# A change to a kernel

A Trainium2 kernel in raw Bass. Each change is traced through the code before it is run; then its result is given, and at the end why.

## The inputs

From the reference program:

~~~python
D_MODEL = 1024
BATCH = 1
SEQ = 256
DEPTH = 1
N_MIXERS = 4
CHUNK = 64
CONV_K = 5
PLE_DIM = 256
GDN_QK_HEADS = 8
GDN_V_HEADS = 16
GDN_HEAD_DIM = 128
GDN_KEY_WIDTH = GDN_QK_HEADS * GDN_HEAD_DIM
GDN_VAL_WIDTH = GDN_V_HEADS * GDN_HEAD_DIM
GDN_CONV_CH = 2 * GDN_KEY_WIDTH + GDN_VAL_WIDTH
GDN_IN = GDN_CONV_CH + GDN_VAL_WIDTH + 4 * GDN_V_HEADS
M2_D_INNER = 2 * D_MODEL
M2_HEAD_DIM = 64
M2_HEADS = M2_D_INNER // M2_HEAD_DIM
M2_GROUPS = 4
M2_HEADS_PER_GROUP = M2_HEADS // M2_GROUPS
M2_STATE = 128
M2_CONV_CH = M2_D_INNER + 2 * M2_GROUPS * M2_STATE
M2_IN = M2_D_INNER + M2_CONV_CH + 2 * M2_HEADS
HG_EXPAND = 128
HG_HEADS = D_MODEL // HG_EXPAND
HG_WIDTH = HG_HEADS * HG_EXPAND
HG_IN = 5 * HG_WIDTH
GLA_HEADS = 4
GLA_KEY_WIDTH = D_MODEL // 2
GLA_VAL_WIDTH = D_MODEL
GLA_K = GLA_KEY_WIDTH // GLA_HEADS
GLA_V = GLA_VAL_WIDTH // GLA_HEADS
GLA_GATE_RANK = 16
GLA_GATE_TEMP = 16.0
GLA_IN = 2 * GLA_KEY_WIDTH + 2 * GLA_VAL_WIDTH + 2 * GLA_GATE_RANK
def setup_inputs(seed=0):
    out = dict(first_inputs(seed))
    for name, value in second_inputs(seed + 1).items():
        if name != "x":
            out[name + "_2"] = value
    return out
def setup_inputs(seed=0):
    import zlib
    import numpy as np
    out = dict(_drawn_inputs(seed))
    spreads = {}
    factors = {'gdn_norm_w': 2.805,
     'moe_b_group': 8.0,
     'moe_b_router': 4.663,
     'e_norm_2': 2.729,
     'e_g_head_2': 4.725,
     'e_s_pool_2': 5.519,
     'o_norm_2': 3.845,
     'o_g_kv_2': 8.0,
     'o_g_q_2': 8.0,
     'o_g_k_2': 8.0}
    for name, (base, spread) in spreads.items():
        noise = np.random.default_rng([zlib.crc32(name.encode()), seed]).standard_normal(out[name].shape)
        drawn = base * np.exp(spread * noise) if base else spread * noise
        out[name] = jnp.asarray(drawn.astype(out[name].dtype))
    for name, factor in factors.items():
        out[name] = (out[name] * factor).astype(out[name].dtype)
    return out
~~~

## The kernel

This version passes the check below. Parts that the changes do not touch are left out, as marked.

~~~python
import numpy as np
import concourse.bass as bass
from concourse import mybir
F32 = mybir.dt.float32
ALU = mybir.AluOpType
ACT = mybir.ActivationFunctionType
AX, AXY = mybir.AxisListType.X, mybir.AxisListType.XY
P = 128
T = 256
NT = T // P
D = 1024
KT = D // P
UC = 256
QKH, VH, HD = 8, 16, 128
REP = VH // QKH
TAPS = 5
EXPERTS, TOPK, HID, GROUPS = 32, 2, 256, 4
EPG = EXPERTS // GROUPS
AH, AD = 4, 256
POOL_WINDOWS = (2, 4, 8, 16)
CH, CD = 16, 64
IH, IDIM = 4, 64
CAP = 32
GRP = 4
STEPS = EXPERTS // GRP
OUT_SLOTS = ((3, 0, 1, 2), (3, 0, 1, 2))
OUT_BANKS = (0, 1, 3, 4)
# ... lines 28 to 30 left out
ALPHA = 2.0 ** 0.25
BIG = 1e30
LEVELS = (1, 2, 4, 8, 16)
NSLOT = 18
TAKEN = -2.0 ** 126
ARENA = 27500
# ... lines 37 to 52 left out
        self.sem, self.base, self.step, self.n = sem, base, step, 0
    def up(self):
        self.n += self.step
        return self.sem, self.step
# ... lines 57 to 59 left out
    def last(self):
        assert self.base + self.n > 0
        return self.sem, self.base + self.n
class Signals:
    def __init__(self, nc):
        self.nc, self.idle, self.lent = nc, {}, []
    def of(self, engine, name, step=1):
        spare = self.idle.setdefault((engine, step), [])
        sem, base = spare.pop(0) if spare else (self.nc.alloc_semaphore(name), 0)
# ... lines 69 to 81 left out
    half = P // 2
# ... lines 83 to 108 left out
        "places": np.tile(np.arange(1, CAP + 1), (P, 1)),
# ... lines 110 to 122 left out
    at, out = 0, {}
# ... lines 124 to 127 left out
class Build:
    def __init__(self, nc, ins, out):
        self.nc, self.ins, self.out = nc, ins, out
        self.signals = Signals(nc)
        self.multiplied = [Signal(nc.alloc_semaphore(f"slot{s}_multiplied"), 0, 1) for s in range(NSLOT)]
        self.arrived = [Signal(nc.alloc_semaphore(f"slot{s}_arrived"), 0, 16) for s in range(NSLOT)]
        self.stored = Signal(nc.alloc_semaphore("output_stored"), 0, 16)
        self.ps = nc.alloc_psum_tensor("ps", [P, 8, 512], F32)
        self.slots = nc.alloc_sbuf_tensor("slots", [P, 6, KT, UC], F32)
        self.warm = nc.alloc_sbuf_tensor("warm", [P, 8], F32)
        self.spill = nc.alloc_sbuf_tensor("spill", [P, 1], mybir.dt.int32)
# ... lines 139 to 141 left out
        self.xt = nc.alloc_sbuf_tensor("xt", [P, KT, T], F32)
# ... lines 143 to 163 left out
    def bank(self, b, n=512, at=0):
        return self.ps[:, b, at:at + n]
    def four(self, b):
        return self.bank(b).rearrange("p (n j) -> p n j", n=4)
    def two(self, b, n=512):
        return self.bank(b, n).rearrange("p (n t) -> p n t", n=2)
    def col(self, k):
        return self.c["columns"][:, k:k + 1]
    def slot(self, s):
        if s < 6:
            return self.slots[:, s]
        if s < NSLOT - 2:
            at = ARENA - (NSLOT - 2 - s) * KT * UC
# ... lines 177 to 182 left out
        SP, filled = self.nc.sync, self.arrived[slot].n // 16
# ... lines 184 to 186 left out
    def project(self, lhs, units, halves, emptied=None, slots=(0, 1, 2, 3), base=0):
        M, groups, done = self.nc.tensor, 4 // halves, []
        for i in range(units // halves):
            cg = i % groups
# ... lines 191 to 204 left out
        M = self.nc.tensor
# ... lines 206 to 214 left out
    def turn_scalar(self, dst, ktiles, banks, turned, kept, scale=None):
        A, n = self.nc.scalar, len(banks)
# ... lines 217 to 225 left out
    def gdn(self):
        al, g, new = self.alloc, Place(), self.signals.of
# ... lines 228 to 261 left out
        g.dm, g.at = (al(n, M8) for n in ("dm", "at"))
# ... lines 263 to 268 left out
        g.step = ((0, 0), (1, 0), (1, 1), (0, 1))
        g.wab_in, g.gate_in, g.common, g.constants, self.x_in = (
            new("SP", n, 16) for n in ("wab_in", "gate_inputs_in", "common_in", "delta_constants_in", "x_in"))
# ... lines 272 to 303 left out
        SP, I = self.nc.sync, self.ins
# ... lines 305 to 358 left out
    def gdn_tensor(self, g):
        M, c, bank, ps = self.nc.tensor, self.c, self.bank, self.ps
        ident, hx, hq = c["ident"], g.halves, g.quarters
# ... lines 362 to 364 left out
        folded = lambda k, cc: self.xt[:, k, tile(cc)]
# ... lines 366 to 514 left out
        for half in range(2):
# ... lines 516 to 539 left out
        M.transpose(self.ps[0:64, 7, 0:P], g.cum[:, :, :, :].rearrange("p c w h -> p (c w h)"), ident).then_inc(
            *g.cum_turned.up())
        for part in range(2):
            project_half(1, 0, part)
        unit_sums(0)
        keys(0)
        for part in range(2):
# ... lines 547 to 553 stand in the diff
                level_y(h, 1)
            if step:
# ... lines 556 to 649 left out
        for cg in range(3):
            self.out_rest(0, cg, 0, 6)
        turn_out(QKH - 1)
        self.out_rest(0, 3, 0, 6)
        M.wait_ge(*self.y_made(2 * QKH))
# ... lines 655 to 670 stand in the diff
        M, s = self.nc.tensor, OUT_SLOTS[1][cg]
        if t == 0 and first == 0:
            M.wait_ge(*self.arrived[s](self.multiplied[s].n + 1))
        for k in range(first, end):
            q = M.matmul(self.out_bank(t, cg), self.yt[:, KT + k, t * P:(t + 1) * P], self.slots[:, s, k, :],
                         start=False, stop=(k == KT - 1), skip_group_check=True)
        if end == KT and t == 0:
            q.then_inc(*self.out_done.up())
        elif end == KT:
            q.then_inc(*self.multiplied[s].up())
    def gdn_scalar(self, g):
        A, bank, two, col, ps, hx = self.nc.scalar, self.bank, self.two, self.col, self.ps, g.halves
# ... lines 683 to 723 left out
        def cross(h):
# ... lines 725 to 727 left out
            for x in range(2):
                for a in range(2):
                    p, w = g.quarters[2 * x + a], a ^ x
                    src = bank(4, 256).rearrange("p (c z i) -> p c z i", c=2, z=4)[p, :, 2 * w:2 * w + 2]
                    q = A.activation(g.W[h % 3][p, :, 2 * w:2 * w + 2, 32 * (1 - a):32 * (2 - a)], src, ACT.Copy,
                                     scale=-1.0)
# ... lines 734 to 738 left out
        def scale_keys(h, n):
# ... lines 740 to 744 left out
            for v in range(REP):
                q = A.activation(g.kk[h % 2][:, n, v, :], g.ktm[:, cc, :], ACT.Copy,
                                 scale=g.rates[:, h, cc, 2 + w, v:v + 1])
            q.then_inc(*g.kk_made.up())
        def decay_state(h, n):
            cc, w = g.step[n]
            A.wait_ge(*g.s_kept(3 * h + n))
            for x in range(2):
                for v in range(REP):
                    q = A.activation(g.Sd[:, w ^ x, v, :], g.S[:, w ^ x, v, :], ACT.Copy,
                                     scale=g.eg[:, x, cc, w ^ x, 2 * h + v:2 * h + v + 1])
            q.then_inc(*g.s_decayed.up())
        def silu(h):
# ... lines 758 to 801 left out
        def keep_v(h):
            A.wait_ge(*g.v_turned(h + 1))
            A.wait_ge(*g.norms(h + 1))
            for cc in range(2):
                q = A.activation(g.vtm[h % 2][:, cc].rearrange("p v e -> p (v e)"), bank(2, 256, cc * 256), ACT.Copy,
                                 scale=g.invk[:, h, cc:cc + 1])
# ... lines 808 to 927 left out
    def gdn_vector(self, g):
        V, bank, ps, hx, c = self.nc.vector, self.bank, self.ps, g.halves, self.c
# ... lines 930 to 933 left out
        wide = lambda n: self.c[n].unsqueeze(1).to_broadcast([P, 2, 256])
# ... lines 935 to 1168 left out
    def moe(self):
        al, g, new = self.alloc, Place(), self.signals.of
        self.top = 0
# ... lines 1172 to 1178 stand in the diff
        g.e1, g.e2, g.o1, g.o2 = (al(n, [P, NT, EPG]) for n in ("e1", "e2", "o1", "o2"))
        g.place, g.rest = al("place", [P, NT, EXPERTS]), al("rest", [P, NT, EXPERTS])
        g.sb, g.sw = (al(n, [P, NT, GRP, CAP]) for n in ("sb", "sw"))
        g.xg = al("xg", [P, KT, P])
        g.sg, g.hm = (al(n, [P, HID]) for n in ("sg", "hm"))
        g.ht, g.swt = al("ht", [P, FT, P]), al("swt", [P, NT, P])
        g.og, g.cr = al("og", [P, D]), al("cr", [P, NT, 1])
        g.pt, g.lnf = al("pt", [P, 2, T]), al("lnf", [P, 2, 2, KT])
        assert self.top <= ARENA - (NSLOT - 8) * KT * UC
        spilled = g.xg[:, :, :].rearrange("p k s -> p (k s)").rearrange("p (z t n) -> p z t n", z=2, t=NT)
        g.sd, g.hd = spilled[:, 0], spilled[:, 1]
        g.hdt = g.og[:, 0:FT * T].rearrange("p (f t) -> p f t", f=FT)
# ... lines 1191 to 1216 stand in the diff
        self.moe_vector(g)
        self.nc.gpsimd.wait_ge(*g.spilled(2))
        self.nc.scalar.wait_ge(*g.spilled(2))
        self.nc.tensor.wait_ge(*g.spilled(2))
        self.nc.sync.wait_ge(*g.spilled(2))
# ... lines 1222 to 1230 left out
        self.moe_end_scalar(g)
        self.moe_end_vector(g)
        self.normed, self.p_embedded = g.normed, g.embedded
# ... lines 1234 to 1242 stand in the diff
        self.fill(RING[11], U_MOE + 11)
# ... lines 1244 to 1284 stand in the diff
                                 g.sb[:, t].rearrange("p e s -> p (e s)"), start=(t == 0), stop=(t == NT - 1),
                                 skip_group_check=True)
                if k % 4 == 3:
                    q.then_inc(*(g.gathered_a if k == 3 else g.gathered).up())
        def scatter(i):
            M.wait_ge(*g.og_a(i + 1))
            M.wait_ge(*g.og_v(i + 1))
# ... lines 1292 to 1295 left out
            q.then_inc(*g.scattered.up())
        def arrived(i, j):
            slots = [RING[(12 * i + 4 * j + e) % NSLOT] for e in range(GRP)]
            for s in slots:
                M.wait_ge(*self.arrived[s](self.multiplied[s].n + 1))
# ... lines 1301 to 1306 stand in the diff
                if half == 0:
                    M.wait_ge(*g.xg_a(i + 1))
                    M.wait_ge(*g.xg_v(i + 1))
# ... lines 1310 to 1340 left out
            for b in range(2):
# ... lines 1342 to 1349 left out
                if b == 0:
                    q.then_inc(*g.downed.up())
            g.down.append(self.multiplied[slots[GRP - 1]].last())
        scatter(STEPS - 1)
# ... lines 1354 to 1368 stand in the diff
                A.wait_ge(*g.hm_made(i))
            A.activation(g.sg[:, :], self.bank(2, HID), ACT.Silu).then_inc(*g.silu.up())
            A.wait_ge(*g.sw_turned(i + 1))
            A.activation(g.swt[:, :, :], self.bank(3, T).rearrange("p (t s) -> p t s", t=NT), ACT.Copy).then_inc(
                *g.swt_kept.up())
            if i + 1 < STEPS:
                A.wait_ge(*g.gathered_a(i + 2))
                A.activation(g.xg[:, 0:4], g.half(0), ACT.Copy).then_inc(*g.xg_a.up())
            A.wait_ge(*g.h_turned(i + 1))
            A.activation(g.ht[:, :, :], self.bank(3, 2 * P, 2 * P).rearrange("p (f s) -> p f s", f=2),
                         ACT.Copy).then_inc(*g.ht_kept.up())
            A.wait_ge(*g.downed(i + 1))
            if i > 0:
                A.wait_ge(*g.scattered(i))
# ... lines 1383 to 1396 stand in the diff
        A.wait_ge(*g.var_ln(n))
# ... lines 1398 to 1413 stand in the diff
        q.then_inc(*g.xt_kept_v.up())
    def norm_stats(self, g, t):
        V, st = self.nc.vector, g.stats
        for n in range(2):
# ... lines 1418 to 1432 stand in the diff
    def moe_vector(self, g):
        V, c, bank, m = self.nc.vector, self.c, self.bank, g.m
        NG = GROUPS + EXPERTS
        def v(q):
            q.then_inc(*g.step.up())
            V.wait_ge(*g.step.last())
        def first_of(o, x, mx, rank, n):
            v(V.tensor_tensor(o, x, mx.to_broadcast([P, NT, n]), ALU.is_equal))
            v(V.tensor_tensor(o, o, rank, ALU.mult))
# ... lines 1442 to 1519 stand in the diff
                V.wait_ge(*g.sw_turned(i))
            V.tensor_tensor(g.sw[:, :, :, :], g.sb[:, :, :, :], wide(g.combv[:, :, GRP * i:GRP * (i + 1)]),
# ... lines 1522 to 1527 stand in the diff
                V.wait_ge(*g.h_turned(i))
            V.tensor_tensor(g.hm[:, :], g.sg[:, :], bank(2, HID, HID), ALU.mult).then_inc(*g.hm_made.up())
            if i + 1 < STEPS:
                V.wait_ge(*g.gathered(i + 2))
                V.tensor_copy(g.xg[:, 4:8], g.half(1)).then_inc(*g.xg_v.up())
# ... lines 1533 to 1536 left out
    def spill_sync(self, g):
        SP = self.nc.sync
        SP.wait_ge(*g.scattered(STEPS))
        for i in range(EXPERTS):
            if i > 0:
                SP.wait_ge(*g.spill_downed(i))
            for z in range(3):
                unit = U_MOE + 12 * (i // GRP) + 4 * z + i % GRP
# ... lines 1545 to 1550 stand in the diff
                M.wait_ge(*g.spill_made(i))
            for t in range(NT):
# ... lines 1553 to 1563 left out
            for b in range(4):
                for f in range(FT):
                    q = M.matmul(bank(4 + b), g.hdt[:, f, (b // 2) * P:(b // 2 + 1) * P],
                                 g.wb[2][:, f * D + (b % 2) * 512:f * D + (b % 2 + 1) * 512], start=False,
                                 stop=True, skip_group_check=True)
# ... lines 1569 to 1574 stand in the diff
                A.wait_ge(*g.spill_made(i))
            for t in range(NT):
# ... lines 1577 to 1579 left out
            A.activation(g.hdt[:, :, :], self.bank(2).rearrange("p (f t) -> p f t", f=FT), ACT.Copy).then_inc(
                *g.spill_kept.up())
    def spill_vector(self, g):
        V = self.nc.vector
        for i in range(EXPERTS):
            if i > 0:
                V.wait_ge(*g.spill_made(i))
            V.tensor_copy(g.cr[:, :, :], g.rest[:, :, i:i + 1]).then_inc(*g.spill_share.up())
            V.wait_ge(*g.spill_share(i + 1))
            V.wait_ge(*g.spill_silu(i + 1))
            for t in range(NT):
                q = V.scalar_tensor_tensor(g.hd[:, t], self.bank(t, HID, HID), g.cr[:, t], g.sd[:, t],
                                           ALU.mult, ALU.mult)
# ... lines 1593 to 1599 stand in the diff
                for f in range(2):
                    q = M.matmul(self.bank(cg, UC, t * UC), g.pt[:, f, t * P:(t + 1) * P],
                                 wp[:, f, cg * UC:(cg + 1) * UC], start=(f == 0), stop=(f == 1),
                                 skip_group_check=True)
            if cg == 1:
                for t in range(NT):
                    self.norm_tensor(g, 1, t, (4 + 2 * t, 5 + 2 * t))
# ... lines 1607 to 1614 stand in the diff
            self.norm_scalar(g, 1, t)
        for t in range(NT):
            self.norm_kept_scalar(g, 1, t, 4 + 2 * t)
    def moe_end_vector(self, g):
        V = self.nc.vector
        V.wait_ge(*g.scattered(STEPS))
        V.wait_ge(g.spill_over.sem, 1)
        def add(t):
# ... lines 1623 to 1636 left out
    def embed(self):
        al, g, new = self.alloc, Place(), self.signals.of
# ... lines 1639 to 1642 left out
        SP, A, V = self.nc.sync, self.nc.scalar, self.nc.vector
# ... lines 1644 to 1648 left out
        SP = self.nc.sync
# ... lines 1650 to 1652 left out
        g.projected = self.project(self.xt, 4, 1, base=4)
    def embed_scalar(self, g):
        A = self.nc.scalar
        for cg in range(4):
# ... lines 1657 to 1660 left out
        V = self.nc.vector
        for cg in range(4):
# ... lines 1663 to 1671 left out
    def even(self):
        al, g, new = self.alloc, Place(), self.signals.of
# ... lines 1674 to 1678 left out
        g.feat, g.st = al("feat", [P, FEATS]), al("st", [P, 4])
# ... lines 1680 to 1692 left out
        g.loaded = new("SP", "even_inputs_in", 16)
# ... lines 1694 to 1712 left out
        SP, I = self.nc.sync, self.ins
# ... lines 1714 to 1731 left out
    def norm_rows_scalar(self, g, src, sq, width, eps):
        A, st = self.nc.scalar, g.st
# ... lines 1734 to 1741 left out
        M, c, bank = self.nc.tensor, self.c, self.bank
# ... lines 1743 to 1770 left out
        g.projected = self.project(self.xt, 4, 1)
# ... lines 1772 to 1833 left out
        M, done = self.nc.tensor, []
# ... lines 1835 to 1846 left out
        A, bank = self.nc.scalar, self.bank
# ... lines 1848 to 1867 left out
        for cg in range(4):
# ... lines 1869 to 1915 left out
        V, c, bank = self.nc.vector, self.c, self.bank
        def v(q):
            q.then_inc(*g.step.up())
            V.wait_ge(*g.step.last())
# ... lines 1920 to 2000 left out
    def odd(self):
        al, g, new = self.alloc, Place(), self.signals.of
# ... lines 2003 to 2005 left out
        g.wki, g.feat, g.rb, g.st = al("wki", [P, KT, 132]), al("feat", [P, FEATS]), al("rb", [BUCKETS, CH]), al("st", [P, 4])
# ... lines 2007 to 2022 left out
        g.loaded, g.bias_out, g.bias_in = (
            new("SP", n, 16) for n in ("odd_inputs_in", "bias_rows_stored", "bias_tiles_in"))
# ... lines 2025 to 2055 left out
        SP, I = self.nc.sync, self.ins
# ... lines 2057 to 2072 left out
    def odd_tensor(self, g):
        M, c, bank = self.nc.tensor, self.c, self.bank
# ... lines 2075 to 2104 left out
        for t in range(NT):
            S = (t + 1) * P
# ... lines 2107 to 2149 left out
        def logits(n):
            t, i = n // 4, n % 4
            S = (t + 1) * P
            if n == 0:
                M.wait_ge(*g.q_kept(4))
                M.wait_ge(*g.k_kept(4))
            else:
                M.wait_ge(*g.biased(n))
            for j in range(4):
                h = 4 * i + j
                r = slice(CD * (h % 2), CD * (h % 2) + CD)
                q = M.matmul(bank(h % 2, S, (j // 2) * S), g.qT[r, h // 2, t * P:(t + 1) * P],
                             g.kT[r, h // 2, 0:S], start=True, stop=True, skip_group_check=True)
            q.then_inc(*g.logits.up())
# ... lines 2164 to 2257 left out
    def odd_scalar(self, g):
        A, bank = self.nc.scalar, self.bank
# ... lines 2260 to 2273 left out
        for t in range(NT):
            S = (t + 1) * P
# ... lines 2276 to 2346 left out
        A.activation(qn, qn, ACT.Exp, scale=-0.5).then_inc(*g.q_exp.up())
# ... lines 2348 to 2360 left out
    def odd_vector(self, g):
        V, c, bank = self.nc.vector, self.c, self.bank
        def v(q):
            q.then_inc(*g.step.up())
            V.wait_ge(*g.step.last())
# ... lines 2366 to 2370 left out
        for t in range(NT):
            S = (t + 1) * P
# ... lines 2373 to 2470 left out
    def odd_gpsimd(self, g):
        G = self.nc.gpsimd
        G.wait_ge(*g.bias_in(2))
        for t in range(NT):
            S = (t + 1) * P
# ... lines 2476 to 2484 left out
    A = {}
# ... lines 2486 to 2496 left out
    wide = lambda w: w.reshape(2, P, D).transpose(1, 0, 2).reshape(P, KT, UC)
# ... lines 2498 to 2502 left out
    g0, e1 = 5 * D, 5 * D + 2 * AH
# ... lines 2504 to 2517 left out
    A["w_route"] = ktile(np.concatenate([I["moe_w_group"][0], I["moe_w_router"][0]], 1))
# ... lines 2519 to 2539 left out
    I = {k: np.asarray(v) for k, v in inputs.items()}
    A = layout(I)
    for k in KEEP:
        A[k] = I[k]
# ... lines 2544 to 2553 left out
    A = arrays_of(inputs)
# ... lines 2555 to 2559 left out
~~~

## The check

Each version is built for the chip and then run in the instruction-level simulator with its race detector on. The run must end, and the outputs must be finite and agree with the reference within bounds. A version can fail by a data race, a semaphore race, a deadlock, NaN or inf, wrong values, a read of memory that it has not written, or a refusal by the build. The simulator fills memory that was never written with NaN and refuses most reads of bytes that still belong to an earlier tile. The race detector takes semaphore waits and drains, with what follows from them, as order. Queue order serves between TensorE's matmuls and transposes, except in the row-tile case below; on another engine it does not order a compute instruction's write after an earlier compute instruction's read, whatever the distance. It also counts as data races, when nothing orders them, two engines on one PSUM bank and 32-partition quadrant, reads included; two matmuls from different row tiles of one tiling mode into one bank and quadrant; and two Pool instructions in which different Q7 cores both read or both write the same 16 partitions, the cores being counted from each operand's start partition. A wait on an engine's compute instruction covers its earlier compute instructions. Most reads of SBUF or PSUM bytes last written under another tensor's name are refused, padding included.

## Change 1, to the kernel above

~~~diff
--- before.py
+++ after.py
@@ -547,7 +547,8 @@
             project_half(1, 1, part)
         for part in range(2):
             project_half(0, 2, part)
-        self.out_free = [g.z_kept(2 * QKH - 1), g.z_kept(2 * QKH), g.y_kept(5 * QKH), g.w_crossed(QKH)]
+        self.out_free = [g.z_kept(2 * QKH - 1), g.z_kept(2 * QKH), g.y_kept(5 * QKH), g.w_crossed(QKH),
+                         g.s_kept(3 * QKH)]
         for h in range(QKH + 1):
             level, step, ahead, last = h < QKH, h > 0, h + 1 < QKH, h == QKH
             if level:
@@ -655,16 +656,18 @@
         for cg in range(4):
             self.out_rest(0, cg, 6, KT)
     def out_bank(self, t, cg):
-        return self.bank(OUT_BANKS[2 * t + cg // 2], UC, cg % 2 * UC)
+        return self.bank(5, UC) if (t, cg) == (1, 3) else self.bank(OUT_BANKS[2 * t + cg // 2], UC, cg % 2 * UC)
     def out_part(self, cg, part):
         M, s, t = self.nc.tensor, OUT_SLOTS[0][cg], part // 2
         if part == 0:
             M.wait_ge(*self.arrived[s](self.multiplied[s].n + 1))
         if part % 2 == 0 and cg % 2 == 0:
             M.wait_ge(*self.out_free[2 * t + cg // 2])
+        if (cg, part) == (3, 2):
+            M.wait_ge(*self.out_free[4])
         for k in range(4 * (part % 2), 4 * (part % 2) + 4):
             q = M.matmul(self.out_bank(t, cg), self.yt[:, k, t * P:(t + 1) * P], self.slots[:, s, k, :],
-                         start=(cg % 2 == 0 and k == 0), stop=False, skip_group_check=True)
+                         start=((cg % 2 == 0 or (t, cg) == (1, 3)) and k == 0), stop=False, skip_group_check=True)
         if part == 3:
             q.then_inc(*self.multiplied[s].up())
     def out_rest(self, t, cg, first, end):
@@ -1172,7 +1175,7 @@
         NG, FT = GROUPS + EXPERTS, HID // P
         g.rows = al("rows", [P, 2, D])
         g.wr, g.br = al("w_route", [P, KT, NG]), al("b_route", [P, NG])
-        g.stats = al("stats", [P, NT, 14])
+        g.stats, g.nm = al("stats", [P, NT, 26]), al("nm", [P, NT])
         g.lg = al("lg", [P, NT, NG])
         g.comb, g.sel = (al(n, [P, NT, GROUPS, EPG]) for n in ("comb", "sel"))
         g.m, g.g1 = al("m", [P, NT, 8]), al("g1", [P, NT, GROUPS])
@@ -1191,26 +1194,32 @@
         g.wb = [self.flat(s) for s in (6, 7, 8)]
         g.selv = g.sel[:, :, :, :].rearrange("p t g e -> p t (g e)")
         g.combv = g.comb[:, :, :, :].rearrange("p t g e -> p t (g e)")
+        g.wgb = g.xg[:, :, 0:2 * NG].rearrange("p k (z n) -> p k z n", z=2)
+        g.shift = g.hm[:, 0:NT * NG].rearrange("p (t n) -> p t n", t=NT)
+        g.raw_units = ((0, 0, 4, 6, 1), (0, 4, 4, 7, 2), (1, 0, 4, 6, 3), (1, 4, 2, 7, 4), (1, 6, 2, 3, 5))
         g.half = lambda b: self.bank(b).rearrange("p (k s) -> p k s", k=KT // 2)
-        g.loaded = new("SP", "moe_inputs_in", 16)
-        (g.turned, g.routed, g.counted, g.spill_max, g.gathered_a, g.gathered, g.sw_turned, g.h_turned, g.downed,
-         g.scattered) = (
-            new("PE", n) for n in ("x_turned_in_banks", "routed", "counted", "spill_max", "gathered_low",
+        g.loaded, g.route_in = new("SP", "moe_inputs_in", 16), new("SP", "route_inputs_in", 16)
+        (g.turned, g.raw_turned, g.folded, g.routed, g.counted, g.spill_max, g.gathered_a, g.gathered, g.sw_turned,
+         g.h_turned, g.downed, g.scattered) = (
+            new("PE", n) for n in ("x_turned_in_banks", "raw_x_turned", "route_sums", "routed", "counted", "spill_max",
+                                   "gathered_low",
                                    "gathered", "weights_turned", "hidden_turned", "down_product", "scattered"))
-        (g.var_ln, g.var_exp, g.group_exp, g.top_exp, g.xt_kept, g.xg_a, g.silu, g.swt_kept, g.ht_kept, g.og_a) = (
-            new("ACT", n) for n in ("var_ln", "var_exp", "group_exp", "top_exp", "xt_kept", "low_rows_kept",
+        (g.var_ln, g.var_exp, g.group_exp, g.top_exp, g.raw_kept, g.scaled, g.xt_kept, g.xg_a, g.silu, g.swt_kept,
+         g.ht_kept, g.og_a) = (
+            new("ACT", n) for n in ("var_ln", "var_exp", "group_exp", "top_exp", "raw_x_kept", "rows_scaled", "xt_kept",
+                                    "low_rows_kept",
                                     "gate_silu", "weights_kept", "hidden_kept", "low_out_kept"))
-        (g.x_added, g.var, g.normed, g.step, g.shifted, g.top_gap, g.selected, g.spilled, g.sw_made,
+        (g.x_added, g.stats_made, g.wgb_made, g.nm_made, g.var, g.normed, g.step, g.shifted, g.top_gap, g.selected, g.spilled, g.sw_made,
          g.sb_made, g.xg_v, g.hm_made, g.og_v, g.centred, g.xt_kept_v) = (
-            new("DVE", n) for n in ("x_added", "variance", "x_normed", "vector_step", "logits_shifted", "top_gap",
+            new("DVE", n) for n in ("x_added", "stats_made", "route_weights_folded", "mean_scaled", "variance", "x_normed", "vector_step", "logits_shifted", "top_gap",
                                     "selected", "any_spilled", "weights_placed", "rows_placed", "high_rows_kept",
                                     "hidden_made", "high_out_kept", "rows_centred", "high_xt_kept"))
         g.spill_in, g.spill_hidden, g.spill_turned, g.spill_downed, g.spill_over, g.spill_silu, g.spill_kept, \
-            g.spill_made, g.spill_share = (
+            g.spill_made, g.spill_share, g.spill_x_turned, g.spill_x_kept = (
                 Signal(self.nc.alloc_semaphore(n), 0, step) for n, step in (
                     ("spilled_weights_in", 16), ("spilled_products", 1), ("spilled_turned", 1),
                     ("spilled_downed", 1), ("spilled_over", 1), ("spilled_silu", 1), ("spilled_kept", 1),
-                    ("spilled_made", 1), ("spilled_share", 1)))
+                    ("spilled_made", 1), ("spilled_share", 1), ("spilled_x_turned", 1), ("spilled_x_kept", 1)))
         self.moe_sync(g)
         self.moe_tensor(g)
         self.moe_scalar(g)
@@ -1234,9 +1243,9 @@
     def moe_sync(self, g):
         SP, I = self.nc.sync, self.ins
         SP.wait_ge(*self.y_made(2 * QKH))
-        SP.dma_start(g.wr[:, :, :], I["w_route"]).then_inc(*g.loaded.up())
-        SP.dma_start(g.br[:, :], I["b_route"].to_broadcast([P, GROUPS + EXPERTS])).then_inc(*g.loaded.up())
-        SP.dma_start(g.lnf, I["lnf"]).then_inc(*g.loaded.up())
+        SP.dma_start(g.wr[:, :, :], I["w_route"]).then_inc(*g.route_in.up())
+        SP.dma_start(g.br[:, :], I["b_route"].to_broadcast([P, GROUPS + EXPERTS])).then_inc(*g.route_in.up())
+        SP.dma_start(g.lnf, I["lnf"]).then_inc(*g.route_in.up())
         SP.dma_start(g.pt[:, :, :], I["pt"]).then_inc(*g.loaded.up())
         for at, name in ((0, "ln_g"), (1, "ln_b")):
             SP.dma_start(g.rows[:, at], I[name][0, 0:1].to_broadcast([P, D])).then_inc(*g.loaded.up())
@@ -1244,41 +1253,65 @@
         for u in (17, 14, 15, 16):
             self.fill(RING[u], U_MOE + u)
         self.fill(RING[13], U_MOE + 13)
-        SP.wait_ge(*g.normed(2))
-        for at, name in ((0, "ln_g"), (1, "ln_b")):
-            SP.dma_start(g.rows[:, at], I[name][0, 1:2].to_broadcast([P, D])).then_inc(*g.loaded.up())
         for u in range(NSLOT, 3 * EXPERTS):
+            if u == 3 * NSLOT:
+                SP.wait_ge(*g.normed(2))
+                for at, name in ((0, "ln_g"), (1, "ln_b")):
+                    SP.dma_start(g.rows[:, at], I[name][0, 1:2].to_broadcast([P, D])).then_inc(*g.loaded.up())
             self.fill(RING[u % NSLOT], U_MOE + u)
         for s in (4, 0, 1, 2, 3, 5):
             self.fill(s, U_PE + s)
     def moe_tensor(self, g):
         M, bank, c = self.nc.tensor, self.bank, self.c
         FT, NG = HID // P, GROUPS + EXPERTS
-        for cg in range(3):
-            self.out_rest(1, cg, 0, KT)
-        self.norm_tensor(g, 0, 0, OUT_BANKS[0:2])
+        def turn_raw(u):
+            t, k0, n, b, added = g.raw_units[u]
+            M.wait_ge(*g.x_added(added))
+            if u > 1:
+                M.wait_ge(*g.raw_kept(u - 1))
+            for k in range(n):
+                q = M.transpose(bank(b, P, k * P), self.x[:, t, (k0 + k) * P:(k0 + k + 1) * P], c["ident"])
+            q.then_inc(*g.raw_turned.up())
+        def route(u):
+            t, k0, n, b, added = g.raw_units[u]
+            M.wait_ge(*g.raw_kept(u + 1))
+            for k in range(k0, k0 + n):
+                q = M.matmul(bank(2 * t, NG), self.xt[:, k, t * P:(t + 1) * P], g.wgb[:, k, 0], start=(k == 0),
+                             stop=(k == KT - 1), skip_group_check=True)
+            if k0 + n == KT:
+                q.then_inc(*g.routed.up())
+        self.out_rest(1, 0, 0, KT)
+        turn_raw(0)
+        turn_raw(1)
+        self.out_rest(1, 1, 0, KT)
+        M.wait_ge(*g.wgb_made(2))
+        for k in range(KT):
+            q = M.matmul(bank(1, 2 * NG), c["ones"], g.wgb[:, k].rearrange("p z n -> p (z n)"), start=(k == 0),
+                         stop=(k == KT - 1), skip_group_check=True)
+        q.then_inc(*g.folded.up())
+        self.out_rest(1, 2, 0, KT)
+        turn_raw(2)
+        route(0)
+        route(1)
         self.out_rest(1, 3, 0, KT)
+        turn_raw(3)
+        route(2)
+        turn_raw(4)
+        route(3)
+        route(4)
         self.projected = [self.out_done(2), self.out_done(4)] + [
-            self.multiplied[OUT_SLOTS[1][cg]].last() for cg in (1, 3)]
-        M.wait_ge(*g.loaded(6))
-        for t in range(NT):
-            M.wait_ge(*g.xt_kept(t + 1))
-            M.wait_ge(*g.xt_kept_v(t + 1))
-            for k in range(KT):
-                q = M.matmul(bank(2, NG, t * NG), self.xt[:, k, t * P:(t + 1) * P], g.wr[:, k, :],
-                             start=(k == 0), stop=(k == KT - 1), skip_group_check=True)
-            if t == 0:
-                self.norm_tensor(g, 0, 1, OUT_BANKS[2:4])
-        q.then_inc(*g.routed.up())
+            self.multiplied[OUT_SLOTS[1][cg]].last() for cg in (1, 2, 3)]
         M.wait_ge(*g.selected(1))
         M.matmul(bank(3, EXPERTS), c["upto_all"], g.selv[:, 0], start=True, stop=True, skip_group_check=True)
         M.matmul(bank(3, EXPERTS, EXPERTS), c["ones"], g.selv[:, 0], start=True, stop=False, skip_group_check=True)
         M.matmul(bank(3, EXPERTS, EXPERTS), c["upto_all"], g.selv[:, 1], start=False, stop=True,
                  skip_group_check=True).then_inc(*g.counted.up())
-        M.wait_ge(*g.spilled(1))
-        M.matmul(bank(1, 1), c["ones"], g.m[:, 0, 0:1], start=True, stop=True).then_inc(*g.spill_max.up())
         def gather(i):
             M.wait_ge(*g.sb_made(i + 1))
+            if i == 0:
+                M.wait_ge(*g.scaled(2))
+            if i == 1:
+                M.wait_ge(*g.normed(2))
             for k in range(KT):
                 for t in range(NT):
                     q = M.matmul(bank(k // 4, P, k % 4 * P), self.x[:, t, k * P:(k + 1) * P],
@@ -1301,6 +1334,9 @@
             return slots
         g.hidden, g.down = [], []
         gather(0)
+        M.wait_ge(*g.spilled(1))
+        M.matmul(bank(3, 1, 4 * P - 1), c["ones"], g.m[:, 0, 0:1], start=True, stop=True,
+                 skip_group_check=True).then_inc(*g.spill_max.up())
         for i in range(STEPS):
             for half in range(2):
                 slots = arrived(i, half)
@@ -1354,15 +1390,33 @@
     def moe_scalar(self, g):
         A = self.nc.scalar
         A.preload_act_table_set("natural_log_exp_and_others")
-        for t in range(NT):
-            self.norm_scalar(g, 0, t)
-            self.norm_kept_scalar(g, 0, t, OUT_BANKS[2 * t])
+        def keep_raw(u):
+            t, k0, n, b, added = g.raw_units[u]
+            A.wait_ge(*g.raw_turned(u + 1))
+            A.activation(self.xt[:, k0:k0 + n, t * P:(t + 1) * P], self.four(b)[:, 0:n], ACT.Copy).then_inc(
+                *g.raw_kept.up())
+        def scale_rows(t):
+            A.wait_ge(*g.nm_made(t + 1))
+            A.wait_ge(*g.raw_turned(2 + 3 * t))
+            A.activation(self.x[:, t], self.x[:, t], ACT.Identity, scale=g.stats[:, t, 25:26],
+                         bias=g.nm[:, t:t + 1]).then_inc(*g.scaled.up())
+        keep_raw(0)
+        self.norm_scalar(g, 0, 0)
+        keep_raw(1)
+        scale_rows(0)
+        for u in (2, 3, 4):
+            keep_raw(u)
+        self.norm_scalar(g, 0, 1)
+        scale_rows(1)
         A.wait_ge(*g.shifted(1))
         A.activation(g.e1[:, :, 0:GROUPS], g.e1[:, :, 0:GROUPS], ACT.Exp).then_inc(*g.group_exp.up())
         A.wait_ge(*g.top_gap(1))
         A.activation(g.m[:, :, 4], g.m[:, :, 4], ACT.Exp).then_inc(*g.top_exp.up())
         A.wait_ge(*g.gathered_a(1))
-        A.activation(g.xg[:, 0:4], g.half(0), ACT.Copy).then_inc(*g.xg_a.up())
+        for k in range(4):
+            q = A.activation(g.xg[:, k], self.bank(0, P, k * P), ACT.Identity, scale=g.lnf[:, 0, 0, k:k + 1],
+                             bias=g.lnf[:, 0, 1, k:k + 1])
+        q.then_inc(*g.xg_a.up())
         for i in range(STEPS):
             A.wait_ge(*g.hidden[i])
             if i > 0:
@@ -1383,14 +1437,14 @@
             A.activation(g.og[:, 0:512], self.bank(0), ACT.Copy).then_inc(*g.og_a.up())
     def norm_tensor(self, g, row, t, banks):
         M = self.nc.tensor
-        M.wait_ge(*g.centred(2 * row + t + 1))
+        M.wait_ge(*g.centred(t + 1))
         for j in range(2):
             for k in range(4):
                 q = M.transpose(self.bank(banks[j], P, k * P), self.x[:, t, (4 * j + k) * P:(4 * j + k + 1) * P],
                                 self.c["ident"])
             q.then_inc(*g.turned.up())
     def norm_scalar(self, g, row, t):
-        A, var = self.nc.scalar, g.stats[:, t, 13:14]
+        A, var = self.nc.scalar, g.stats[:, t, 25:26]
         n = 2 * row + t + 1
         A.wait_ge(*g.var(n))
         A.activation(var, var, ACT.Ln, bias=self.col(1)).then_inc(*g.var_ln.up())
@@ -1398,16 +1452,16 @@
         A.activation(var, var, ACT.Exp, scale=-0.5).then_inc(*g.var_exp.up())
     def norm_kept_scalar(self, g, row, t, bank):
         A = self.nc.scalar
-        A.wait_ge(*g.loaded(6))
-        A.wait_ge(*g.turned(2 * (2 * row + t) + 1))
+        A.wait_ge(*g.route_in(3))
+        A.wait_ge(*g.turned(2 * t + 1))
         for k in range(4):
             q = A.activation(self.xt[:, k, t * P:(t + 1) * P], self.bank(bank, P, k * P), ACT.Identity,
                              scale=g.lnf[:, row, 0, k:k + 1], bias=g.lnf[:, row, 1, k:k + 1])
         q.then_inc(*g.xt_kept.up())
     def norm_kept_vector(self, g, row, t, bank):
         V = self.nc.vector
-        V.wait_ge(*g.loaded(6))
-        V.wait_ge(*g.turned(2 * (2 * row + t) + 2))
+        V.wait_ge(*g.route_in(3))
+        V.wait_ge(*g.turned(2 * t + 2))
         for k in range(4, KT):
             q = V.tensor_scalar(self.xt[:, k, t * P:(t + 1) * P], self.bank(bank, P, (k - 4) * P),
                                 g.lnf[:, row, 0, k:k + 1], g.lnf[:, row, 1, k:k + 1], ALU.mult, ALU.add)
@@ -1418,15 +1472,15 @@
             q = V.bn_stats(st[:, t, 6 * n:6 * n + 6], self.x[:, t, n * 512:(n + 1) * 512])
         q.then_inc(*g.step.up())
         V.wait_ge(*g.step.last())
-        V.bn_aggr(st[:, t, 12:14], st[:, t, 0:12]).then_inc(*g.var.up())
+        V.bn_aggr(st[:, t, 24:26], st[:, t, 0:12]).then_inc(*g.var.up())
     def norm_centre(self, g, row, t):
         V, st, x = self.nc.vector, g.stats, self.x[:, t]
         V.wait_ge(*g.var_exp(2 * row + t + 1))
-        V.tensor_scalar(x, x, st[:, t, 12:13], st[:, t, 13:14], ALU.subtract, ALU.mult).then_inc(*g.centred.up())
+        V.tensor_scalar(x, x, st[:, t, 24:25], st[:, t, 25:26], ALU.subtract, ALU.mult).then_inc(*g.centred.up())
     def norm_rows(self, g, row, t):
         V, x = self.nc.vector, self.x[:, t]
-        V.wait_ge(*g.loaded(6 + 2 * row))
-        V.wait_ge(*g.turned(2 * (2 * row + t) + 2))
+        V.wait_ge(*g.loaded(3 + 2 * row))
+        V.wait_ge(*(g.gathered(1) if row == 0 else g.turned(2 * t + 2)))
         V.tensor_tensor(x, x, g.rows[:, 0], ALU.mult).then_inc(*g.step.up())
         V.wait_ge(*g.step.last())
         V.tensor_tensor(x, x, g.rows[:, 1], ALU.add).then_inc(*g.normed.up())
@@ -1442,78 +1496,100 @@
             v(V.tensor_reduce(m[:, :, 7], o, AX, ALU.max))
             v(V.tensor_tensor(o, o, m[:, :, 7].unsqueeze(2).to_broadcast([P, NT, n]), ALU.is_equal))
         V.wait_ge(*self.x_in(1))
-        for t in range(NT):
-            for j in range(2):
-                V.wait_ge(*self.projected[2 * t + j])
-                x = self.x[:, t, j * 512:(j + 1) * 512]
-                V.scalar_tensor_tensor(x, x, ALPHA, bank(OUT_BANKS[2 * t + j]), ALU.mult, ALU.add).then_inc(
-                    *g.x_added.up())
-            V.wait_ge(*g.x_added.last())
-            self.norm_stats(g, t)
-            self.norm_centre(g, 0, t)
-            self.norm_kept_vector(g, 0, t, OUT_BANKS[2 * t + 1])
-            self.norm_rows(g, 0, t)
+        base = bank(1, 2 * NG).rearrange("p (z n) -> p z n", z=2)
+        def add_out(n, t, at, width, b):
+            V.wait_ge(*self.projected[n])
+            x = self.x[:, t, at:at + width]
+            V.scalar_tensor_tensor(x, x, ALPHA, bank(b, width), ALU.mult, ALU.add).then_inc(*g.x_added.up())
+            V.wait_ge(*g.x_added(n + 1))
+            for m in range(at // UC, (at + width) // UC):
+                q = V.bn_stats(g.stats[:, t, 6 * m:6 * m + 6], self.x[:, t, m * UC:(m + 1) * UC])
+            q.then_inc(*g.stats_made.up())
+        def variance(t):
+            V.wait_ge(*g.stats_made(2 + 3 * t))
+            V.bn_aggr(g.stats[:, t, 24:26], g.stats[:, t, 0:24]).then_inc(*g.var.up())
+        def logits(t):
+            V.wait_ge(*g.var_exp(t + 1))
+            V.scalar_tensor_tensor(g.nm[:, t:t + 1], g.stats[:, t, 24:25], -1.0, g.stats[:, t, 25:26], ALU.mult,
+                                   ALU.mult).then_inc(*g.nm_made.up())
+            V.wait_ge(*g.nm_made(t + 1))
+            V.wait_ge(*g.folded(1))
+            v(V.scalar_tensor_tensor(g.shift[:, t], base[:, 0], g.nm[:, t:t + 1], g.br[:, :], ALU.mult, ALU.add))
+            V.wait_ge(*g.routed(t + 1))
+            v(V.scalar_tensor_tensor(g.lg[:, t], bank(2 * t, NG), g.stats[:, t, 25:26], g.shift[:, t], ALU.mult,
+                                     ALU.add))
+        add_out(0, 0, 0, 512, 0)
+        add_out(1, 0, 512, 512, 1)
+        variance(0)
+        V.wait_ge(*g.route_in(3))
+        for z in range(2):
+            V.tensor_tensor(g.wgb[:, :, z], g.wr[:, :, :], g.lnf[:, 0, z].unsqueeze(2).to_broadcast([P, KT, NG]),
+                            ALU.mult).then_inc(*g.wgb_made.up())
+        add_out(2, 1, 0, 512, 3)
+        V.wait_ge(*g.folded(1))
+        v(V.tensor_tensor(g.br[:, :], g.br[:, :], base[:, 1], ALU.add))
+        add_out(3, 1, 512, UC, 4)
+        logits(0)
+        add_out(4, 1, 768, UC, 5)
+        variance(1)
+        logits(1)
         r4 = c["rank4"].rearrange("p (t n) -> p t n", t=NT)
         r8 = c["rank8"].rearrange("p (t n) -> p t n", t=NT)
         lg, g1, e1, e2, o1, o2 = g.lg, g.g1, g.e1, g.e2, g.o1, g.o2
         comb, sel = g.comb, g.sel
         gl = lg[:, :, 0:GROUPS]
-        V.wait_ge(*g.routed(1))
-        v(V.tensor_tensor(lg[:, :, :], bank(2, NT * NG).rearrange("p (t n) -> p t n", t=NT),
-                          g.br[:, :].unsqueeze(1).to_broadcast([P, NT, NG]), ALU.add))
         v(V.tensor_reduce(m[:, :, 0], gl, AX, ALU.max))
         V.tensor_tensor(e1[:, :, 0:GROUPS], gl, m[:, :, 0].unsqueeze(2).to_broadcast([P, NT, GROUPS]),
                         ALU.subtract).then_inc(*g.shifted.up())
         first_of(g1[:, :, :], gl, m[:, :, 0].unsqueeze(2), r4, GROUPS)
+        byg = lambda x: (x.unsqueeze(2).to_broadcast([P, NT, GROUPS, EPG]),
+                         g1[:, :, :].unsqueeze(3).to_broadcast([P, NT, GROUPS, EPG]))
+        el = lg[:, :, GROUPS:].rearrange("p t (g e) -> p t g e", g=GROUPS)
+        v(V.tensor_tensor(comb[:, :, :, :], el, byg(e2)[1], ALU.mult))
+        v(V.tensor_reduce(e2[:, :, :], comb[:, :, :, :].rearrange("p t g e -> p t e g"), AX, ALU.add))
+        v(V.tensor_reduce(m[:, :, 2], e2[:, :, :], AX, ALU.max))
+        first_of(o1[:, :, :], e2[:, :, :], m[:, :, 2].unsqueeze(2), r8, EPG)
+        v(V.scalar_tensor_tensor(e2[:, :, :], o1[:, :, :], -BIG, e2[:, :, :], ALU.mult, ALU.add))
+        v(V.tensor_reduce(m[:, :, 3], e2[:, :, :], AX, ALU.max))
+        first_of(o2[:, :, :], e2[:, :, :], m[:, :, 3].unsqueeze(2), r8, EPG)
+        v(V.tensor_tensor(e2[:, :, :], o1[:, :, :], o2[:, :, :], ALU.add))
+        V.tensor_tensor(sel[:, :, :, :], *byg(e2), ALU.mult).then_inc(*g.selected.up())
+        V.tensor_tensor(m[:, :, 4], m[:, :, 3], m[:, :, 2], ALU.subtract).then_inc(*g.top_gap.up())
+        place, rest = g.place, g.rest
+        wide = lambda w: w.unsqueeze(3).to_broadcast([P, NT, GRP, CAP])
+        places = c["places"].unsqueeze(1).unsqueeze(1).to_broadcast([P, NT, GRP, CAP])
+        def rows_placed(i):
+            V.tensor_tensor(g.sb[:, :, :, :], places, wide(place[:, :, GRP * i:GRP * (i + 1)]), ALU.is_equal).then_inc(
+                *g.sb_made.up())
+        V.wait_ge(*g.counted(1))
+        v(V.tensor_tensor(place[:, :, :], bank(3, NT * EXPERTS).rearrange("p (t n) -> p t n", t=NT),
+                          g.selv, ALU.mult))
+        rows_placed(0)
+        v(V.tensor_scalar(rest[:, :, :], place[:, :, :], CAP + 0.5, None, ALU.is_ge))
+        V.tensor_reduce(m[:, 0, 0:1], rest[:, :, :], AXY, ALU.max).then_inc(*g.spilled.up())
         V.wait_ge(*g.group_exp(1))
         v(V.tensor_reduce(m[:, :, 1], e1[:, :, 0:GROUPS], AX, ALU.add))
         v(V.reciprocal(m[:, :, 1], m[:, :, 1]))
-        el = lg[:, :, GROUPS:].rearrange("p t (g e) -> p t g e", g=GROUPS)
-        for t in range(NT):
-            v(V.tensor_tensor(comb[:, t], el[:, t], g1[:, t, :].unsqueeze(2).to_broadcast([P, GROUPS, EPG]), ALU.mult))
-        for a, b in ((0, 1), (2, 3), (0, 2)):
-            v(V.tensor_tensor(comb[:, :, a], comb[:, :, a], comb[:, :, b], ALU.add))
-        v(V.tensor_copy(e1[:, :, :], comb[:, :, 0]))
-        v(V.tensor_reduce(m[:, :, 2], e1[:, :, :], AX, ALU.max))
-        first_of(o1[:, :, :], e1[:, :, :], m[:, :, 2].unsqueeze(2), r8, EPG)
-        v(V.scalar_tensor_tensor(e2[:, :, :], o1[:, :, :], -BIG, e1[:, :, :], ALU.mult, ALU.add))
-        v(V.tensor_reduce(m[:, :, 3], e2[:, :, :], AX, ALU.max))
-        first_of(o2[:, :, :], e2[:, :, :], m[:, :, 3].unsqueeze(2), r8, EPG)
-        V.tensor_tensor(m[:, :, 4], m[:, :, 3], m[:, :, 2], ALU.subtract).then_inc(*g.top_gap.up())
         V.wait_ge(*g.top_exp(1))
         v(V.tensor_scalar(m[:, :, 5], m[:, :, 4], 1.0, None, ALU.add))
         v(V.reciprocal(m[:, :, 5], m[:, :, 5]))
         v(V.tensor_tensor(m[:, :, 5], m[:, :, 5], m[:, :, 1], ALU.mult))
         v(V.tensor_tensor(m[:, :, 6], m[:, :, 5], m[:, :, 4], ALU.mult))
-        v(V.tensor_tensor(e2[:, :, :], o1[:, :, :], o2[:, :, :], ALU.add))
-        byg = lambda x, t: (x[:, t].unsqueeze(1).to_broadcast([P, GROUPS, EPG]),
-                            g1[:, t, :].unsqueeze(2).to_broadcast([P, GROUPS, EPG]))
-        for t in range(NT):
-            q = V.tensor_tensor(sel[:, t], *byg(e2, t), ALU.mult)
-        q.then_inc(*g.selected.up())
         v(V.tensor_tensor(o1[:, :, :], o1[:, :, :], m[:, :, 5].unsqueeze(2).to_broadcast([P, NT, EPG]), ALU.mult))
         v(V.tensor_tensor(o2[:, :, :], o2[:, :, :], m[:, :, 6].unsqueeze(2).to_broadcast([P, NT, EPG]), ALU.mult))
         v(V.tensor_tensor(o1[:, :, :], o1[:, :, :], o2[:, :, :], ALU.add))
+        v(V.tensor_tensor(comb[:, :, :, :], *byg(o1), ALU.mult))
+        V.wait_ge(*g.gathered(1))
+        for k in range(4, KT):
+            q = V.tensor_scalar(g.xg[:, k], self.bank(1, P, (k - 4) * P), g.lnf[:, 0, 0, k:k + 1],
+                                g.lnf[:, 0, 1, k:k + 1], ALU.mult, ALU.add)
+        q.then_inc(*g.xg_v.up())
         for t in range(NT):
-            v(V.tensor_tensor(comb[:, t], *byg(o1, t), ALU.mult))
-        place, rest = g.place, g.rest
-        V.wait_ge(*g.counted(1))
-        v(V.tensor_tensor(place[:, :, :], bank(3, NT * EXPERTS).rearrange("p (t n) -> p t n", t=NT),
-                          g.selv, ALU.mult))
-        v(V.tensor_scalar(rest[:, :, :], place[:, :, :], CAP + 0.5, None, ALU.is_ge))
-        V.tensor_reduce(m[:, 0, 0:1], rest[:, :, :], AXY, ALU.max).then_inc(*g.spilled.up())
+            self.norm_rows(g, 0, t)
         V.wait_ge(*g.spilled(1))
         v(V.tensor_tensor(rest[:, :, :], rest[:, :, :], g.combv, ALU.mult))
         V.wait_ge(*g.spill_max(1))
-        V.tensor_copy(self.spill[:, 0:1], bank(1, 1)).then_inc(*g.spilled.up())
-        wide = lambda w: w.unsqueeze(3).to_broadcast([P, NT, GRP, CAP])
-        places = c["places"].unsqueeze(1).unsqueeze(1).to_broadcast([P, NT, GRP, CAP])
-        def rows_placed(i):
-            V.tensor_tensor(g.sb[:, :, :, :], places, wide(place[:, :, GRP * i:GRP * (i + 1)]), ALU.is_equal).then_inc(
-                *g.sb_made.up())
-        rows_placed(0)
-        V.wait_ge(*g.gathered(1))
-        V.tensor_copy(g.xg[:, 4:8], g.half(1)).then_inc(*g.xg_v.up())
+        V.tensor_copy(self.spill[:, 0:1], bank(3, 1, 4 * P - 1)).then_inc(*g.spilled.up())
         for i in range(STEPS):
             V.wait_ge(*g.sb_made(i + 1))
             if i > 0:
@@ -1522,6 +1598,8 @@
                             ALU.mult).then_inc(*g.sw_made.up())
             if i + 1 < STEPS:
                 V.wait_ge(*g.sw_made(i + 1))
+                if i == 0:
+                    V.wait_ge(*g.gathered(1))
                 rows_placed(i + 1)
             V.wait_ge(*g.silu(i + 1))
             if i > 0:
@@ -1545,6 +1623,15 @@
                 SP.dma_start(g.wb[z], self.ins["wu"][unit].rearrange("p a b -> p (a b)")).then_inc(*g.spill_in.up())
     def spill_tensor(self, g):
         M, FT, bank = self.nc.tensor, HID // P, self.bank
+        M.wait_ge(*g.og_a(STEPS))
+        M.wait_ge(*g.og_v(STEPS))
+        for j in range(KT // 2):
+            for k in range(2):
+                for t in range(NT):
+                    q = M.transpose(bank(j, P, (2 * k + t) * P), self.x[:, t, (2 * j + k) * P:(2 * j + k + 1) * P],
+                                    self.c["ident"])
+            q.then_inc(*g.spill_x_turned.up())
+        M.wait_ge(*g.spill_x_kept(KT // 2))
         for i in range(EXPERTS):
             M.wait_ge(*g.spill_in(3 * i + 3))
             if i > 0:
@@ -1569,6 +1656,9 @@
             q.then_inc(*(g.spill_over if i == EXPERTS - 1 else g.spill_downed).up())
     def spill_scalar(self, g):
         A, FT = self.nc.scalar, HID // P
+        for j in range(KT // 2):
+            A.wait_ge(*g.spill_x_turned(j + 1))
+            A.activation(self.xt[:, 2 * j:2 * j + 2, :], self.two(j), ACT.Copy).then_inc(*g.spill_x_kept.up())
         for i in range(EXPERTS):
             A.wait_ge(*g.spill_hidden(i + 1))
             if i > 0:
@@ -1593,7 +1683,7 @@
             q.then_inc(*g.spill_made.up())
     def moe_end_tensor(self, g):
         M, wp = self.nc.tensor, self.flat(4).rearrange("p (f n) -> p f n", f=2)
-        M.wait_ge(*g.loaded(6))
+        M.wait_ge(*g.loaded(3))
         M.wait_ge(*self.arrived[4](self.multiplied[4].n + 1))
         for cg in range(4):
             for t in range(NT):
@@ -1607,8 +1697,8 @@
         q.then_inc(*self.multiplied[4].up())
         g.embedded = self.multiplied[4].last()
         for t in range(NT):
-            M.wait_ge(*g.xt_kept(NT + t + 1))
-            M.wait_ge(*g.xt_kept_v(NT + t + 1))
+            M.wait_ge(*g.xt_kept(t + 1))
+            M.wait_ge(*g.xt_kept_v(t + 1))
     def moe_end_scalar(self, g):
         self.nc.scalar.preload_act_table_set("natural_log_exp_and_others")
         for t in range(NT):
~~~

### Trace

1. Hunks in order.
 - `out_free` gains `g.s_kept(3 * QKH)`.
 - `out_bank` sends (t, cg) = (1, 3) to bank 5. `out_part` waits `out_free[4]` at (3, 2) and gives that group its own start.
 - Arena: `stats` goes from 14 to 26 columns, `nm` is new, `wgb` is a view of `xg` and `shift` a view of `hm`.
 - New signals: `route_in`, `raw_turned`, `folded`, `raw_kept`, `scaled`, `stats_made`, `wgb_made`, `nm_made`, and two spill semaphores.
 - `moe_sync`: three DMAs count on `route_in`; the second `rows` load moves to u = 54.
 - `moe_tensor`: raw transposes into banks 6, 7, 3; column sums in bank 1; logits in banks 0 and 2; `spill_max` moves to bank 3, column 511.
 - `moe_scalar`: raw copies, in-place row scaling, affine `xg` for step 0.
 - `norm_*`: indices for row 1 only.
 - `moe_vector`: split adds, folded logits, reordered routing.
 - Spill path: rebuilds `xt`. End: `loaded(3)`, `xt_kept(t + 1)`.

2. Bank 5. `decay_state` waits `s_kept(3 * h + n)`, so `s_kept` likely rises three times per head; over the `QKH` heads that is 24 = `3 * QKH`, so the target is likely a value the passing code's counting reaches. `start` is now true for (1, 3) at k = 0, so bank 5's `has_written` bits are cleared and the columns of this group are overwritten. Bank 4 keeps only cg = 2, which starts itself. The call site of `out_part(3, 2)` and the other users of bank 5 are left out; nothing printed contradicts the wait.

3. Does the arena assert still hold? The limit is 27500 − 10·2048 = 7020 floats. Running sum: rows 2048, wr 2336, br 2372, stats 2424, nm 2426, lg 2498, comb/sel 2626, m 2642, g1 2650, e/o 2714, place/rest 2842, sb/sw 3354, xg 4378, sg/hm 4890, ht 5146, swt 5402, og 6426, cr 6428, pt 6940, lnf 6972. That is 6972 floats, or 27888 bytes against 28080. It fits; rounding inside `alloc` is not printed.

4. Algebra. `wgb[..., 0]` = wr·g and `wgb[..., 1]` = wr·b. `c["ones"]` sums both over all rows into `base`. `br += base[:, 1]`, `nm` = −mean·rstd, `shift = base0·nm + br`, `lg = raw·rstd + shift`. This is the layer norm followed by the route matmul. Each `scalar_tensor_tensor` has one PSUM tensor input, which the Trainium skill's PSUM page allows.

5. Units. u0 (k 0–3, bank 6, add 1), u1 (k 4–7, bank 7, add 2), u2 (bank 6, add 3), u3 (k 4–5, bank 7, add 4), u4 (k 6–7, bank 3, add 5). `turn_raw(2)` waits `raw_kept(1)`, freeing bank 6; `turn_raw(3)` waits 2, freeing bank 7. `turn_raw(4)` writes bank 3, last read by `add_out(2)`, and `x_added(5)` covers it. `routed` rises at u1 (4+4 = 8) and u4 (6+2 = 8), so twice, as `routed(t + 1)` expects.

6. Do PE and DVE meet on a bank?
 - Bank 1 sums wait `wgb_made(2)`, issued after `add_out(1)` read bank 1.
 - Bank 0 logits follow `x_added(1)`.
 - `out_rest(1, 3)` in bank 5 may run while DVE reads bank 4; the banks are separate.
 - `gather(0)` overwrites banks 0 and 1 after `sb_made(1)`, which follows every read of `base` and of both logits.
 - `counted` in bank 3 follows `raw_kept(5)`, waited in `route(4)`.

7. Deadlock walk.
 - PE stops at `wgb_made(2)`; DVE needs only `out_done(4)`, issued before, and the loads behind `x_in(1)` and `route_in(3)`.
 - DVE stops at `folded(1)` after `add_out(2)`; PE has passed `out_rest(1, 1)` and needs only `wgb_made(2)`.
 - ACT stops in `scale_rows(0)` at `nm_made(1)`, before `keep_raw(2)`. DVE gives it after `add_out(3)`, which needs `out_rest(1, 2)`; PE does that before any `raw_kept(3)` wait.
 - DVE's `routed(1)` needs `raw_kept(2)`, which ACT gives before `scale_rows(0)`.
 - `turn_raw(4)` needs `add_out(4)`, behind `routed(1)`, already issued.
 No cycle.

8. Same-engine order. ACT's Exp writes `stats[..., 25]` and ACT reads it as `scale`; the Trainium skill's VectorE page says a ScalarE value read soon after can be stale without a wait. Here `nm_made(t + 1)` follows DVE's `var_exp(t + 1)` wait, so the order exists. The in-place `x` scaling also waits `raw_turned(2)` or `raw_turned(5)`, so the transposes are done, and the bn_stats reads precede `var`.

9. Stats. `add_out` fills chunks (0,1), (2,3), (0,1), (2), (3); `stats_made` totals 5 and `variance` waits 2 then 5. `bn_aggr` reads 24 columns and writes 24:26, with no overlap. Row 1 uses 0:12 and again 24:26; every row-0 reader is behind `scaled` or a DVE wait.

10. `wgb` lives in `xg`. PE reads it through `route(4)`; ACT writes `xg` after `gathered_a(1)`, later in PE order. Its view shares the name. `shift` in `hm` is read under a waited `v` before step 0 writes `hm`. Whether `yt` could lie in the `xg` bytes is decided in left-out lines.

11. Step 0 of the experts. `gather(0)` takes x scaled but without gain and bias, and `xg·g + b` supplies them. Empty slots then hold b rather than 0, but their column of `sw` is zero, so they add nothing. `norm_rows` waits `gathered(1)` before changing x, and `gather(1)` waits `normed(2)`. Steps 1–7 copy plainly.

12. Routing order. `e1` is no longer a DVE scratch, so ACT's exponent on it runs freely until `group_exp(1)`. `byg` has three free dimensions, like `rows_placed`. `g.lnf` is passed bare to `dma_start`, so `x.unsqueeze(2)` on an allocation is plausible. The group sum by `tensor_reduce` over "p t e g" has one nonzero term, hence is exact. `m[:, 0, 0:1]` is rewritten after `first_of` waited on later DVE steps.

13. Is bank 3 column 511 in the way of step 0? The hidden transposes also cover columns 256–511. DVE reads column 511 before issuing `sw_made(1)`; the products PE transposes into bank 3, `sw` and `hm`, are both written later on DVE than that read. The preceding write waits `spilled(1)`, later than the `place` read. Closed.

14. Counts on SP. `loaded` has 3 DMAs, then 2 after `normed(2)`, which itself waits `loaded(3)`, so no later DMA can fill the first count. At u = 54 the earlier fills need units 0–35, that is steps 0–2, which do not need the new rows. Row 1 waits 5.

15. Spill path. Transposes use banks 0–3 after `og_a(8)` and `og_v(8)`. Column (2k+t)·128 matches `two(j)` as [k, 256 tokens]. PE waits four copies before using `xt`. By then x holds the gained rows.

16. End. `turned`, `centred` and `xt_kept` now rise only in row 1, so t-based counts fit; `var` and `var_exp` keep 2·row + t + 1. The body of `add(t)` is left out.

17. No printed line gives a fault. The riskiest new access is the in-place scaling of `x` beside raw transposes and gathers, closed by `raw_turned(2 + 3 * t)`, `scaled(2)`, `gathered(1)` and `normed(2)`. The residual risk is bank 5's unseen users. The forecast is a pass.

Verdict before the run: it passes the check (chance of passing: 82 in 100).

### Result

The version passed the check. It also gave the right result on a Trainium2 chip.

## Why change 1 passed

A near version failed with a semaphore race:

~~~text
SemaphoreRace: DVE (I-7648) waits for semaphore $137 wab_in >= 64, which can be met by SP (I-6447) (incremented it to 32), SP (I-6448) (incremented it to 48), SP (I-6449) (incremented it to 64) and also by SP (I-6450) (incremented it to 80), SP (I-6451) (incremented it to 96), SP (I-6452) (incremented it to 112): on hardware the wait may pass after either.
~~~

From that version to this one (the hunks that bear on the fault; 2 others are left out):

~~~diff
--- before.py
+++ after.py
@@ -1199,5 +1199,5 @@
         g.raw_units = ((0, 0, 4, 6, 1), (0, 4, 4, 7, 2), (1, 0, 4, 6, 3), (1, 4, 2, 7, 4), (1, 6, 2, 3, 5))
         g.half = lambda b: self.bank(b).rearrange("p (k s) -> p k s", k=KT // 2)
-        g.loaded = new("SP", "moe_inputs_in", 16)
+        g.loaded, g.route_in = new("SP", "moe_inputs_in", 16), new("SP", "route_inputs_in", 16)
         (g.turned, g.raw_turned, g.folded, g.routed, g.counted, g.spill_max, g.gathered_a, g.gathered, g.sw_turned,
          g.h_turned, g.downed, g.scattered) = (
@@ -1244,7 +1244,7 @@
         SP, I = self.nc.sync, self.ins
         SP.wait_ge(*self.y_made(2 * QKH))
-        SP.dma_start(g.wr[:, :, :], I["w_route"]).then_inc(*g.loaded.up())
-        SP.dma_start(g.br[:, :], I["b_route"].to_broadcast([P, GROUPS + EXPERTS])).then_inc(*g.loaded.up())
-        SP.dma_start(g.lnf, I["lnf"]).then_inc(*g.loaded.up())
+        SP.dma_start(g.wr[:, :, :], I["w_route"]).then_inc(*g.route_in.up())
+        SP.dma_start(g.br[:, :], I["b_route"].to_broadcast([P, GROUPS + EXPERTS])).then_inc(*g.route_in.up())
+        SP.dma_start(g.lnf, I["lnf"]).then_inc(*g.route_in.up())
         SP.dma_start(g.pt[:, :, :], I["pt"]).then_inc(*g.loaded.up())
         for at, name in ((0, "ln_g"), (1, "ln_b")):
@@ -1480,5 +1480,5 @@
     def norm_rows(self, g, row, t):
         V, x = self.nc.vector, self.x[:, t]
-        V.wait_ge(*g.loaded(6 + 2 * row))
+        V.wait_ge(*g.loaded(3 + 2 * row))
         V.wait_ge(*(g.gathered(1) if row == 0 else g.turned(2 * t + 2)))
         V.tensor_tensor(x, x, g.rows[:, 0], ALU.mult).then_inc(*g.step.up())
@@ -1522,5 +1522,5 @@
         add_out(1, 0, 512, 512, 1)
         variance(0)
-        V.wait_ge(*g.loaded(3))
+        V.wait_ge(*g.route_in(3))
         for z in range(2):
             V.tensor_tensor(g.wgb[:, :, z], g.wr[:, :, :], g.lnf[:, 0, z].unsqueeze(2).to_broadcast([P, KT, NG]),
@@ -1684,5 +1684,5 @@
     def moe_end_tensor(self, g):
         M, wp = self.nc.tensor, self.flat(4).rearrange("p (f n) -> p f n", f=2)
-        M.wait_ge(*g.loaded(6))
+        M.wait_ge(*g.loaded(3))
         M.wait_ge(*self.arrived[4](self.multiplied[4].n + 1))
         for cg in range(4):
~~~

The easiest place to break is the early wait for the routing inputs. DVE now needs `g.wr`, `g.br` and `g.lnf` before `g.pt` and the two `g.rows` loads have to be in.

In the near version all six first DMAs counted on `g.loaded`, and DVE waited `g.loaded(3)`. The message shows that semaphore as the recycled `wab_in`. The first six raise it to 32, 48, 64, 80, 96 and 112, so its base is 16 and `loaded(3)` is 64. The message says increments of the later three can also meet that wait. The DMA skill page gives the chip's reason: engines finish independently, so increments of a later DMA can fill the count while an earlier one is incomplete.

This version gives the three routing DMAs their own `g.route_in` and waits `g.route_in(3)`, the total of everything on it. `g.loaded` then carries three DMAs first. The next two come only after `SP.wait_ge(*g.normed(2))`, and `norm_rows` waits `g.loaded(3 + 2 * row)`, that is 3, before row 0 can raise `normed`. So `loaded(3)` in `norm_rows` and in `moe_end_tensor` cannot be filled by the later pair, and `loaded(5)` is again a full total.

The trace in hindsight. The forecast was right. Step 14 decided most of it: three DMAs on `loaded`, then two only behind `normed(2)`, so the first count cannot be filled by later ones. Step 1 records that three DMAs count on `route_in` and step 7 uses `route_in(3)`, but no step says that this wait is safe because it equals the whole total. Step 17 ranked the in-place scaling of `x` as riskiest and did not name the semaphore split. One sentence of step 4 is inexact: the `scalar_tensor_tensor` that makes `g.nm` reads only `g.stats` and no PSUM, so the right count is at most one PSUM tensor input, which still keeps the rule. Step 2 (bank 5's other users, the `decay_state` calls), step 10 (`yt`) and step 16 (`add(t)`) rested on left-out lines. The simulator pass settles them for the check, and the separate chip run gave the right result.

To carry over. When a change adds an earlier wait for only some of the DMAs counted on one semaphore, check that the wait equals the total of everything counted on it, or that the later DMAs are issued only after something that follows the earlier ones' arrival.
